# A change to a kernel

A Trainium2 kernel in Tile. Each change is traced through the code before it is run; then its result is given, and at the end why.

## The inputs

From the reference program:

~~~python
D_MODEL = 1024
BATCH = 1
SEQ = 4096
DEPTH = 1
CHUNK = 64
Q_BLOCK = 128
EPS = 1e-6
N_HEADS_A = 8
N_KV_A = 2
HEAD_DIM = 64
ROT_DIM = HEAD_DIM // 4
ROPE_THETA = 500000.0
N_IDX_HEADS = 8
IDX_DIM = 32
IDX_ROT_DIM = IDX_DIM // 4
TOPK_MAX = 256
WIDTH_A = N_HEADS_A * HEAD_DIM
POOL_WINDOWS = (2, 4, 8, 16)
N_POOL_GROUPS = 4
POOL_GROUP_DIM = 128
WIDTH_B = N_POOL_GROUPS * POOL_GROUP_DIM
N_BRANCHES = 2
SPLIT_SIZES = (
    WIDTH_A,
    N_KV_A * HEAD_DIM,
    N_KV_A * HEAD_DIM,
    N_IDX_HEADS * IDX_DIM,
    IDX_DIM,
    N_IDX_HEADS,
    WIDTH_A,
    WIDTH_B,
    WIDTH_B,
    N_BRANCHES * D_MODEL,
)
D_IN = int(sum(SPLIT_SIZES))
SPLIT_POINTS = [int(s) for s in np.cumsum(SPLIT_SIZES)[:-1]]
kernel_name = "hybrid_dsa_pool_gated_block"
_drawn_inputs = setup_inputs
def setup_inputs(seed: int = 0) -> dict:
    key = jax.random.key(seed)
    ks = jax.random.split(key, 13)
    f32 = jnp.float32
    x = jax.random.normal(ks[0], (BATCH, SEQ, D_MODEL), f32)
    offsets = jax.random.randint(ks[1], (BATCH, 1), 0, 100000, dtype=jnp.int32)
    positions = (jnp.arange(SEQ, dtype=jnp.int32)[None, :] + offsets).astype(jnp.int32)
    norm_g = 1.0 + 0.02 * jax.random.normal(ks[2], (DEPTH, D_MODEL), f32)
    w_in = jax.random.normal(ks[3], (DEPTH, D_MODEL, D_IN), f32) * D_MODEL ** -0.5
    merge_bias = 0.02 * jax.random.normal(ks[4], (DEPTH, N_BRANCHES, D_MODEL), f32)
    q_norm_g = 1.0 + 0.02 * jax.random.normal(ks[5], (DEPTH, HEAD_DIM), f32)
    k_norm_g = 1.0 + 0.02 * jax.random.normal(ks[6], (DEPTH, HEAD_DIM), f32)
    pool_w = jax.random.normal(ks[7], (DEPTH, N_POOL_GROUPS, POOL_GROUP_DIM, POOL_GROUP_DIM), f32) * POOL_GROUP_DIM ** -0.5
    pool_scale = 1.0 + 0.1 * jax.random.normal(ks[8], (DEPTH, WIDTH_B), f32)
    w_branch_a = jax.random.normal(ks[9], (DEPTH, WIDTH_A, D_MODEL), f32) * WIDTH_A ** -0.5
    w_branch_b = jax.random.normal(ks[10], (DEPTH, WIDTH_B, D_MODEL), f32) * WIDTH_B ** -0.5
    w_out = jax.random.normal(ks[11], (DEPTH, D_MODEL, D_MODEL), f32) * D_MODEL ** -0.5
    return {"x": x, "positions": positions, "norm_g": norm_g, "w_in": w_in,
            "merge_bias": merge_bias, "q_norm_g": q_norm_g, "k_norm_g": k_norm_g,
            "pool_w": pool_w, "pool_scale": pool_scale, "w_branch_a": w_branch_a,
            "w_branch_b": w_branch_b, "w_out": w_out}
def setup_inputs(seed=0):
    import zlib
    import numpy as np
    out = dict(_drawn_inputs(seed))
    spreads = {}
    factors = {'norm_g': 5.536, 'merge_bias': 8.0, 'q_norm_g': 8.0, 'k_norm_g': 8.0}
    for name, (base, spread) in spreads.items():
        noise = np.random.default_rng([zlib.crc32(name.encode()), seed]).standard_normal(out[name].shape)
        drawn = base * np.exp(spread * noise) if base else spread * noise
        out[name] = __import__('jax').numpy.asarray(drawn.astype(out[name].dtype))
    for name, factor in factors.items():
        out[name] = (out[name] * factor).astype(out[name].dtype)
    return out
~~~

## The kernel

This version passes the check below. Parts that the changes do not touch are left out, as marked.

~~~python
import math
from contextlib import ExitStack
from statistics import NormalDist
import numpy as np
import concourse.bass as bass
import concourse.tile as tile
from concourse import mybir
F32 = mybir.dt.float32
F32R = mybir.dt.float32r
BF = mybir.dt.bfloat16
I32 = mybir.dt.int32
U8 = mybir.dt.uint8
AF = mybir.ActivationFunctionType
OP = mybir.AluOpType
AX = mybir.AxisListType
PSUM = bass.MemoryType.PSUM
DRAM = bass.MemoryType.DRAM
S, D, P = 4096, 1024, 128
NB = S // P
KT = D // P
CH = 512
NCH = S // CH
EPS = 1e-6
C_Q, C_K, C_V, C_QI, C_KI, C_WI = 0, 512, 640, 768, 1024, 1056
C_ZA, C_U, C_ZB, C_GA, C_GB = 1064, 1576, 2088, 2600, 3624
NROW = 1064
INV_FREQ = [1.0, 0.1939227432012558, 0.03760603070259094, 0.007292664609849453,
            0.0014142135623842478, 0.00027424818836152554, 5.3182957344688475e-05,
            1.0313385246263351e-05,
            1.0, 0.03760603070259094, 0.0014142135623842478, 5.3182957344688475e-05]
# ... lines 31 to 36 stand in the diff
SGN = 1
WR = 2
WWAIT = 5
RL = 4
RLAG = 1
CHN = 4.0
SLK = 0.3
BKE = 2.0
BKA = 1.5
BKD = 3.0
PSS = 0.2
AHEAD = 0.03
def bc(ap, shape):
    return ap.to_broadcast(shape)
class K:
    def __init__(self, tc, a):
        self.tc, self.nc, self.a = tc, tc.nc, a
        self.es = ExitStack()
        self.cp = self.es.enter_context(tc.tile_pool(name="consts", reuse_waits="tile", bufs=1))
        self.dp = self.es.enter_context(tc.tile_pool(name="scratch", bufs=1, space=DRAM))
    def consts(self):
        nc, cp, a = self.nc, self.cp, self.a
        self.esi = ExitStack()
        ci = self.ci = self.esi.enter_context(self.tc.tile_pool(name="constsi", reuse_waits="tile", bufs=1))
        self.flag = cp.tile([P, NB], F32, name="flag")
        self.es1 = ExitStack()
        c1 = self.es1.enter_context(self.tc.tile_pool(name="consts1", reuse_waits="tile", bufs=1))
        ii = c1.tile([P, P], I32, name="ii")
        nc.gpsimd.iota(ii, pattern=[[1, P]], base=0, channel_multiplier=-1)
        self.ident = cp.tile([P, P], F32, name="ident")
        nc.vector.tensor_scalar(self.ident, ii, 0.0, None, op0=OP.is_equal)
        self.kis = ci.tile([P, S], F32R, name="kis")
        self.wi = ci.tile([P, NB, 8], F32, name="wi")
        self.qn2 = ci.tile([P, NB, 9], F32, name="qn2")
        self.cst = cp.tile([P, a["cst"].shape[1]], F32, name="cst")
# ... lines 72 to 74 left out
    def tables(self, pt):
        nc, a = self.nc, self.a
        with self.tc.tile_pool(name="prep", reuse_waits="tile", bufs=1) as sp:
            rows = sp.tile([28, P], F32, name="rows")
            nc.sync.dma_start(rows[0:8], a["norm_g"].rearrange("o (t p) -> (o t) p", p=P))
            nc.sync.dma_start(rows[8:24], a["merge_bias"].rearrange("o b (t p) -> (o b t) p", p=P))
            nc.sync.dma_start(rows[24:28], a["pool_scale"].rearrange("o (t p) -> (o t) p", p=P))
# ... lines 82 to 84 left out
            nc.sync.dma_start(gq[:, 0], bass.AP(tensor=a["q_norm_g"].tensor, offset=a["q_norm_g"].offset,
                                                ap=[[0, P], [1, 64]]))
            nc.sync.dma_start(gq[:, 1], bass.AP(tensor=a["k_norm_g"].tensor, offset=a["k_norm_g"].offset,
                                                ap=[[0, P], [1, 64]]))
            nc.sync.dma_start(self.cst, a["cst"])
            nc.vector.tensor_scalar(self.gqk[:, 0:8], bc(gq[:, 0:1], [P, 8, 64]), 0.125, None, op0=OP.mult)
            nc.vector.tensor_copy(self.gqk[:, 8:10], bc(gq[:, 1:2], [P, 2, 64]))
            pos_f = sp.tile([NB, P], F32, name="pos_f")
            nc.vector.tensor_copy(pos_f, pos_i)
            nc.tensor.transpose(pt[:, 0:28], rows, self.ident[:28, :28])
            nc.tensor.transpose(pt[:, 32:64], pos_f, self.ident[:NB, :NB])
            nc.vector.tensor_copy(self.col, pt[:, 0:28])
            pos = sp.tile([P, NB], F32, name="pos")
            nc.vector.tensor_copy(pos, pt[:, 32:64])
            sh = [P, NB, 12]
            ang = sp.tile(sh, F32, name="ang")
            nc.vector.tensor_tensor(ang, bc(pos[:, :, None], sh), bc(self.cst[:, None, 0:12], sh), op=OP.mult)
# ... lines 102 to 108 left out
            nc.vector.tensor_tensor(nl, n, nh, op=OP.subtract)
# ... lines 110 to 123 left out
    def rsqrt(self, pool, v, shape):
# ... lines 125 to 128 left out
        nc.vector.reciprocal(y, t)
# ... lines 130 to 133 left out
    def mm3(self, out, lh, ll, rh, rl, kt):
        nc = self.nc
        for k in range(kt):
            nc.tensor.matmul(out, lh(k), rh(k), start=(k == 0), stop=False)
            nc.tensor.matmul(out, lh(k), rl(k), start=False, stop=False)
            nc.tensor.matmul(out, ll(k), rh(k), start=False, stop=(k == kt - 1))
    def phase1(self):
        nc, tc, a = self.nc, self.tc, self.a
        self.rowD = self.dp.tile([S, NROW], F32, name="rowD")
# ... lines 143 to 145 left out
        with ExitStack() as es:
            sp = es.enter_context(tc.tile_pool(name="p1", reuse_waits="tile", bufs=2))
            esx = ExitStack()
            xp = esx.enter_context(tc.tile_pool(name="p1x", reuse_waits="tile", bufs=2, side="right"))
            wp = es.enter_context(tc.tile_pool(name="p1w", reuse_waits="tile", bufs=1))
            pp = es.enter_context(tc.tile_pool(name="p1ps", reuse_waits="tile", bufs=2, space=PSUM))
            X, H, M, R, W = {}, {}, {}, {}, {}
            gn = xp.tile([P, D], F32, name="gn", bufs=1)
            def ep():
                esx.close()
                self.esr = ExitStack()
                self.early = self.esr.enter_context(tc.tile_pool(name="a2e", reuse_waits="tile", bufs=2, side="right"))
# ... lines 158 to 161 left out
            def stats(t):
                rs = sp.tile([P, 1], F32, name="rs", bufs=3)
                sq = xp.tile([P, D], BF, name="sq")
                nc.scalar.activation(sq, X[t], AF.Square, accum_out=rs)
# ... lines 166 to 168 left out
            def transp(t, f):
# ... lines 170 to 172 left out
                pt = pp.tile([P, 4, P], F32, name="pt")
                for k in range(4):
                    c = (f * 4 + k) * P
                    nc.tensor.transpose(pt[:, k], X[t][:, c:c + P], self.ident)
                s = slice(f * 4, f * 4 + 4)
                nc.scalar.activation(h[:, s], pt, AF.Copy)
                nc.vector.tensor_tensor(l[:, s], pt, h[:, s].bitcast(F32), op=OP.subtract)
# ... lines 180 to 182 left out
            def project(t, key, c0=0, c1=None):
                if t not in M:
                    M[t] = (pp.tile([P, 1024], F32, name="ma"), pp.tile([P, 512], F32, name="mb"))
# ... lines 186 to 191 left out
            def evac(t):
                ma, mb = M.pop(t)
                r = sp.tile([P, NROW], F32, name="row", bufs=3)
                qk = ma[:, 0:640].rearrange("p (h d) -> p h d", d=64)
                sq = sp.tile([P, 10, 64], F32, name="sqk")
                nc.scalar.activation(sq, qk, AF.Square)
# ... lines 198 to 202 left out
                nc.vector.tensor_tensor(rq, qk, bc(ss[:, :, None], [P, 10, 64]), op=OP.mult)
                nc.scalar.activation(r[:, 640:768], ma[:, 640:768], AF.Copy)
                nc.scalar.activation(r[:, 768:NROW], mb[:, 0:296], AF.Copy)
                nc.gpsimd.tensor_tensor(rq, rq, self.gqk, op=OP.mult)
                ri = r[:, 768:1056].rearrange("p (h d) -> p h d", d=32)
                for v, h, half, o in ((rq, 10, 8, 0), (ri, 9, 4, 8)):
                    sh = [P, h, 2, half]
                    x12 = v[:, :, 0:2 * half].rearrange("p h (s e) -> p h s e", s=2)
                    mc = sp.tile(sh, F32, name=f"mc{half}")
                    ms = sp.tile(sh, F32, name=f"ms{half}")
                    cos = self.trig[:, t, None, None, o:o + half]
                    sin = self.trig[:, t, None, None, 12 + o:12 + o + half]
                    nc.gpsimd.tensor_tensor(mc, x12, bc(cos, sh), op=OP.mult)
                    nc.gpsimd.tensor_tensor(ms, x12, bc(sin, sh), op=OP.mult)
                    nc.gpsimd.tensor_tensor(x12[:, :, 0], mc[:, :, 0], ms[:, :, 1], op=OP.subtract)
                    nc.gpsimd.tensor_tensor(x12[:, :, 1], ms[:, :, 0], mc[:, :, 1], op=OP.add)
                nc.sync.dma_start(self.rowD[t * P:(t + 1) * P], r)
                R[t] = r
            def index_key(t):
                r = R.pop(t)
# ... lines 223 to 227 left out
                nc.gpsimd.tensor_copy(k4, bc(r[:, None, C_KI:C_KI + 32], [P, 4, 32]))
                pk = pp.tile([P, 4, P], F32, name="pt")
                nc.tensor.transpose(pk[:, 0], k4.rearrange("p r d -> p (r d)"), self.ident)
                ks = self.kis[:, t * P:(t + 1) * P]
                nc.scalar.activation(ks, pk[:, 0], AF.Copy)
                for p0 in (32, 96):
                    nc.vector.tensor_tensor(ks[p0:p0 + 32], pk[p0:p0 + 32, 0], ks[p0:p0 + 32].bitcast(F32),
                                            op=OP.subtract)
            def weights(key, c0, w):
# ... lines 237 to 240 left out
                for o in range(0, w, 128):
# ... lines 242 to 244 left out
                    todo.append((slice(o, e), raw[:, :, :e - o]))
                def part():
                    q, r = todo.pop(0)
                    nc.scalar.activation(hi[:, :, q], r, AF.Copy)
                    nc.vector.tensor_tensor(lo[:, :, q], r, hi[:, :, q].bitcast(F32), op=OP.subtract)
# ... lines 250 to 261 left out
            pg = pp.tile([P, 1024], F32, name="ma")
            for f in range(2):
                fs = slice(f * 512, f * 512 + 512)
                nc.tensor.matmul(pg[:, fs], one, grow[:, fs], start=True, stop=True)
            nc.scalar.activation(gn, pg, AF.Copy)
# ... lines 267 to 290 left out
            self.tables(pp.tile([P, 512], F32, name="pt"))
# ... lines 292 to 335 left out
    def split(self, pool, src, shape, name, bufs=2):
# ... lines 337 to 342 left out
    def guess(self, room, pc):
# ... lines 344 to 353 left out
        ks = take(1)
        nc.vector.tensor_reduce(ks, self.qn2[:, :, 8], axis=AX.X, op=OP.add)
        ones = take(P)
        nc.vector.memset(ones, 1.0 / (S * 32))
        nc.tensor.matmul(pc, ones, ks, start=True, stop=True)
# ... lines 359 to 375 left out
        nc.scalar.activation(sd, sd, AF.Sqrt, scale=m2)
        nc.vector.tensor_scalar(sd, sd, 1e-20, None, op0=OP.max)
        nc.vector.reciprocal(t, sd)
        for _ in range(3):
# ... lines 380 to 391 left out
    def phase_index(self):
# ... lines 393 to 398 left out
        es = ExitStack()
        sp = es.enter_context(tc.tile_pool(name="a2", reuse_waits="tile", bufs=2))
        rp = es.enter_context(tc.tile_pool(name="a2r", reuse_waits="tile", bufs=1))
        pp = es.enter_context(tc.tile_pool(name="a2ps", reuse_waits="tile", bufs=2, space=PSUM))
# ... lines 403 to 416 left out
        now = 0
        pend = []
        def later(n, f, *args):
            pend.append((now + n, f, args))
        def due():
            for x in [x for x in pend if x[0] <= now]:
                pend.remove(x)
                x[1](*x[2])
# ... lines 425 to 428 left out
        Q = {}
        def prep(b):
            q = sp.tile([P, 256], F32, name="qi")
            nc.sync.dma_start(q, self.rowD[b * P:(b + 1) * P, C_QI:C_QI + 256])
            t = sp.tile([P, 8, P], F32R, name="qT")
            yield
            q4 = [sp.tile([P, 4, 4, 32], F32, name="q4", bufs=2) for _ in range(2)]
            for f in range(2):
                nc.gpsimd.tensor_copy(q4[f], bc(q[:, f * P:(f + 1) * P].rearrange("p (h d) -> p h d", d=32)
                                                [:, :, None, :], [P, 4, 4, 32]))
                use("pool", 1.1)
            yield
            yield
            for f in range(2):
                yield
                pt = pp.tile([P, 4, P], F32, name="pt", bufs=1)
                for h in range(4):
                    nc.tensor.transpose(pt[:, h], q4[f][:, h].rearrange("p r d -> p (r d)"), self.ident)
                tp = use("pe", 0.44)
                yield
                sl = t[:, f * 4:f * 4 + 4]
                use("dve", 0.6, use("act", 0.48, tp) + 0.2)
                nc.scalar.activation(sl, pt, AF.Copy)
                v.tensor_tensor(sl[64:], pt[64:], sl[64:].bitcast(F32), op=OP.subtract)
            Q[b] = t
        def scores(b):
            L = P * (b + 1)
            acc = where[b]
            t = Q.pop(b)
            last = 8 * (-(-L // 1024))
            def piece(o, h):
                n = min(1024, L - o)
                ps = pp.tile([P, 1024], F32, name="ps")
# ... lines 462 to 464 left out
                tp = use("pe", n * 0.42e-3, ps_free[-2])
                me = len(ps_free)
                ps_free.append(tp + 1.2)
                def relu():
                    rl = sp.tile([P, 1024], F32, name="rl", bufs=RL)
# ... lines 470 to 504 left out
        def topk(g):
# ... lines 506 to 508 left out
            T = sp.tile([P, 8], F32, name="tk_t")[:, :n]
# ... lines 510 to 534 left out
            for i in range(7):
                SG = {}
                for j, b in enumerate(g):
                    L = P * (b + 1)
                    sg = SG[b] = sp.tile([P, S], mybir.dt.float8e4, name="sg", bufs=SGN)
                    for e, o in enumerate(range(0, L, EV)):
                        m = min(EV, L - o)
                        nc.scalar.activation(sg[:, o:o + m], where[b][:, o:o + m], AF.Sign, bias=T[:, j:j + 1],
                                             scale=-1.0, accum_out=s4[:, e, j:j + 1], saturate=False)
# ... lines 544 to 590 left out
        def finish(b, j, sg, T, ss):
            L = P * (b + 1)
            acc = where[b]
            n_p = -(-L // 1024)
# ... lines 595 to 600 left out
                z = sp.tile([P, 1024], F32, name="rl", bufs=RL)
# ... lines 602 to 607 left out
            sel = sp.tile([P, 4], F32, name="sel")
# ... lines 609 to 614 left out
            for p in range(n_p):
                o = p * 1024
                n = min(1024, L - o)
                bt = sp.tile([P, 1024], BF, name="bt", bufs=2)
# ... lines 619 to 636 left out
        def pool(c, g, pu, pz):
# ... lines 638 to 644 left out
            def sums():
                nc.gpsimd.tensor_copy(halo[g], u[:, w2:])
                use("pool", 0.2 + 0.62 * (g + 1))
                cur, lo, sh = u, 0, 1
                for i in range(g + 1):
                    nx = sp.tile([P, 16 + w2], F32, name=f"s{i % 2}", bufs=PB)
                    nc.gpsimd.tensor_tensor(nx[:, lo + sh:], cur[:, lo + sh:], cur[:, lo:16 + w2 - sh], op=OP.add)
                    cur, lo, sh = nx, lo + sh, sh * 2
                if c == 0:
                    nc.gpsimd.tensor_tensor(cur[:, 16:32], cur[:, 16:32], self.cst[:, 32 + 16 * g:48 + 16 * g],
                                            op=OP.mult)
                zs = sp.tile([P, w2], F32, name="zsm", bufs=3)
                v.tensor_tensor(zs, pz, sg, op=OP.mult)
                use("dve", 0.4)
                later(2, mean, cur, zs)
# ... lines 660 to 674 left out
            def mix(ph, pl, zs):
                pm = pp.tile([P, w2], F32, name="pd", bufs=3)
# ... lines 677 to 679 left out
            def scale(pm, zs):
# ... lines 681 to 724 left out
        def weight(s, m):
            def parts():
                raw = raws.pop((s, m))
                hi = self.early.tile([P, KT, P], F32R, name="wgh", bufs=5)
                lo = self.early.tile([P, KT, P], F32R, name="wgl", bufs=5)
                nc.scalar.activation(hi, raw, AF.Copy)
                use("act", 0.95)
                W[s, m] = (hi, lo)
                later(1, rest, raw, hi, lo)
            def rest(raw, hi, lo):
                nc.gpsimd.tensor_tensor(lo, raw, hi.bitcast(F32), op=OP.subtract)
# ... lines 736 to 738 left out
            later(1 if m < 2 else WWAIT, parts)
        def due_all():
            nonlocal now
            while pend:
                due()
                now += 1
        def load_b(pool, c):
            out = []
            for i in range(2):
                t = pool.tile([P, 4, CH], F32R, name=f"h{i}", bufs=1)
                nc.sync.dma_start(t.bitcast(F32), self.bD[i][:, :, c * CH:(c + 1) * CH].rearrange("k p n -> p k n"))
                out.append(t)
# ... lines 751 to 757 left out
        def project_b(s):
            G = []
            todo = [self.gD[8 + m, :, c * CH:(c + 1) * CH] for c in range(S // CH) for m in range(8)]
            for c in range(S // CH):
                if c + 1 < S // CH:
                    chunk(s, c + 1)
                bh, bl = H.pop((s, c))
                for m in range(8):
                    while len(G) < 3 and todo:
                        d = todo.pop(0)
                        G.append((d, sp.tile([P, CH], F32, name="sgm", bufs=SGB)))
                        nc.sync.dma_start(G[-1][1], d)
                    dst, gb = G.pop(0)
                    pd = pp.tile([P, CH], F32, name="pd", bufs=3)
                    wh, wl = (w[:, 4 * (m % 2):4 * (m % 2) + 4] for w in W[s, m // 2])
                    for k in range(4):
# ... lines 774 to 776 left out
                        if k == 1:
                            yield
# ... lines 779 to 782 left out
                    later(1, out)
                    yield
        def dense():
            for s, mine in enumerate(sweeps):
                if mine[0][0] == "y":
                    yield from project_b(s)
                    continue
                nxt = len(sweeps[s + 1]) if s + 1 < len(sweeps) else 0
                for c in range(S // w2):
                    if c + 1 < S // w2:
                        chunk(s, c + 1)
                    elif nxt:
                        chunk(s + 1, 0)
                    hh, hl = H.pop((s, c))
                    pu = None
                    for m, (kind, i) in enumerate(mine):
                        pd = pp.tile([P, w2], F32, name="pd", bufs=3)
                        wh, wl = W[s, m]
                        for k in range(KT):
# ... lines 802 to 805 left out
                            if k == 3:
                                yield
                        if kind == "u":
                            pu = pd
                        elif kind == "zb":
                            later(1, pool, c, i, pu, pd)
                        else:
                            later(1, gate, c, kind, i, pd)
                        if c == S // w2 - 1 and m < nxt:
                            weight(s + 1, m)
                        if c == S // w2 - 2 and m < 2 and nxt:
                            fetch(s + 1, m)
                        yield
        def slot(i):
            g = groups[i] if i < len(groups) else []
            q = groups[i - 1] if i > 0 else []
            L = sum(P * (b + 1) for b in g)
            n = sum(8 * -(-P * (b + 1) // 1024) for b in g)
            l = sum(P * (b + 1) for b in q)
            ve = n * 0.15 + L * 8 * 1.04e-3 + l * 3.2e-3 + (18 if q else 0) + 2 * len(q)
            sc = n * 0.05 + L * 8 * 0.834e-3 + 7 * (l * 0.834e-3 + 0.28 * evals(q)) + 1.0 * len(g)
# ... lines 827 to 832 left out
        slots = [slot(i) for i in range(len(groups) + 1)]
        total_t = sum(slots)
        di = dense()
        first = prep(order[0])
        for halves in range(8):
            now += 1
            due()
            next(di)
            next(first, None)
        self.guess(ring[:, RING - 1200:], pp.tile([P, w2], F32, name="pd", bufs=3)[:, 0:1])
        for _ in first:
            pass
        nxt = order[1:]
        ahead = iter(())
# ... lines 847 to 850 left out
        for i, t in enumerate(slots):
            chain = ahead
            ahead = topk(groups[i]) if i < len(groups) else None
            if ahead:
                next(ahead)
            wait = set(groups[i - 1]) if i > 0 else set()
            g = groups[i] if i < len(groups) else []
            total = sum(8 * (-(-P * (b + 1) // 1024)) for b in g)
            done = 0
            def walk():
                for b in g:
                    c = nxt.pop(0) if nxt else None
                    pr = prep(c) if c is not None else iter(())
                    n_s = 8 * (-(-P * (b + 1) // 1024))
                    d = 0
                    for j, _ in enumerate(scores(b)):
                        while d < 8 * (j + 1) / n_s:
                            next(pr, None)
                            d += 1
                        yield
            sc = walk()
            want = (max(rl_free), "act") if i > 0 else None
            while want or done < total:
                now += 1
                due()
                pe = clk["pe"]
                if wait <= ready:
                    while want and want[0] <= max(pe, clk[want[1]]) + SLK and clk[want[1]] <= pe + BKE:
                        want = next(chain, None)
                k = 0
                while done < total and k < 2 and ps_free[-2] <= clk["pe"] + PSS and clk["act"] <= pe + BKA and \
                        clk["dve"] <= pe + BKD and past + t * done / total <= total_t * (halves / 1024 + AHEAD):
                    done += 1
                    k += 1
                    next(sc)
                if next(di, 0) is None:
# ... lines 887 to 890 left out
            for _ in sc:
                pass
            past += t
        for _ in di:
            now += 1
            due()
        due_all()
        es.close()
        self.esr.close()
        self.phase_exact()
        self.esi.close()
    def phase_exact(self):
        nc, tc, a = self.nc, self.tc, self.a
        with ExitStack() as es:
            sp = es.enter_context(tc.tile_pool(name="x", reuse_waits="tile", bufs=1))
            pp = es.enter_context(tc.tile_pool(name="xps", reuse_waits="tile", bufs=1, space=PSUM))
            one = sp.tile([P, 1], F32, name="one")
            nc.vector.memset(one, 1.0)
            pc = pp.tile([1, NB], F32, name="pc")
            nc.tensor.matmul(pc, one, self.flag, start=True, stop=True)
            cnt = sp.tile([1, NB + 1], I32, name="cnt")
            tot = sp.tile([1, 1], F32, name="tot")
            nc.vector.tensor_reduce(tot, pc, axis=AX.X, op=OP.add)
            nc.vector.tensor_copy(cnt[:, 0:NB], pc)
            nc.vector.tensor_copy(cnt[:, NB:NB + 1], tot)
            total = nc.values_load(cnt[0:1, NB:NB + 1], min_val=0, max_val=S)
            with tc.If(total > 0):
                with tc.For_i(2, NB) as b:
                    nb = nc.values_load(cnt[0:1, bass.ds(b, 1)], min_val=0, max_val=P)
                    with tc.If(nb > 0):
                        self.exact_block(b)
    def exact_block(self, b):
        nc, tc, a = self.nc, self.tc, self.a
        v = nc.vector
        with ExitStack() as es:
            sp = es.enter_context(tc.tile_pool(name="xb", reuse_waits="tile", bufs=1))
            pp = es.enter_context(tc.tile_pool(name="xbps", reuse_waits="tile", bufs=1, space=PSUM))
            row = self.rowD.rearrange("(t p) c -> t p c", p=P)[bass.ds(b, 1)].rearrange("t p c -> (t p) c")
# ... lines 929 to 931 left out
            nc.sync.dma_start(lim, a["cst"][:, 96 + 7 * NB:96 + 8 * NB][:, bass.ds(b, 1)])
            q4 = sp.tile([P, 8, 4, 32], F32, name="q4")
            nc.gpsimd.tensor_copy(q4, bc(q[:, 0:256].rearrange("p (h d) -> p h d", d=32)[:, :, None, :], [P, 8, 4, 32]))
            t = sp.tile([P, 8, P], F32R, name="t")
            for f in range(2):
                pt = pp.tile([P, 4, P], F32, name="pt")
                for h in range(4):
                    nc.tensor.transpose(pt[:, h], q4[:, f * 4 + h].rearrange("p r d -> p (r d)"), self.ident)
                sl = t[:, f * 4:f * 4 + 4]
                nc.scalar.activation(sl, pt, AF.Copy)
                v.tensor_tensor(sl[64:], pt[64:], sl[64:].bitcast(F32), op=OP.subtract)
            acc = sp.tile([P, S], F32, name="acc")
            work = sp.tile([P, S], F32, name="work")
            for p in range(4):
# ... lines 946 to 949 left out
                v.tensor_scalar(acc[:, o:o + 1024], key, lim, -3e38, op0=OP.is_ge, op1=OP.mult)
                sm = sp.tile([P, 1024], F32, name="sm")
                for h in range(8):
                    ps = pp.tile([P, 1024], F32, name="ps", bufs=2)
                    for s in range(0, 1024, 512):
                        nc.tensor.matmul(ps[:, s:s + 512], t[:, h], self.kis[:, o + s:o + s + 512], start=True,
                                         stop=True)
                    rl = sp.tile([P, 1024], F32, name="rl", bufs=2)
                    nc.scalar.activation(rl, ps, AF.Relu)
                    w = q[:, C_WI - C_QI + h:C_WI - C_QI + h + 1]
                    if h == 0:
                        v.tensor_scalar(sm, rl, w, None, op0=OP.mult)
                    else:
                        v.scalar_tensor_tensor(sm, rl, w, sm, op0=OP.mult, op1=OP.add)
                v.tensor_tensor(acc[:, o:o + 1024], acc[:, o:o + 1024], sm, op=OP.add)
            v.tensor_copy(work, acc)
            m8 = sp.tile([P, 8], F32, name="m8")
            for _ in range(32):
                v.max(m8, work)
                v.match_replace(out=work, in_to_replace=m8, in_values=work, imm_value=-3.3e38)
            v.tensor_tensor(work, work, acc, op=OP.is_equal)
            bt = sp.tile([P, S], BF, name="bt")
            v.tensor_scalar(bt, work, -1e30, None, op0=OP.mult)
            nc.sync.dma_start(self.biasD[bass.ds(b, 1)].rearrange("t p c -> (t p) c"), bt)
    def phase_attention(self):
        nc, tc, a = self.nc, self.tc, self.a
        self.oD = self.dp.tile([4, P, S], F32, name="oD")
        es = ExitStack()
# ... lines 978 to 1114 stand in the diff
        es = ExitStack()
        sp = es.enter_context(tc.tile_pool(name="c", reuse_waits="tile", bufs=2))
        wp = es.enter_context(tc.tile_pool(name="cw", reuse_waits="tile", bufs=1))
        pp = es.enter_context(tc.tile_pool(name="cps", reuse_waits="tile", bufs=2, space=PSUM))
        v = nc.vector
        w2 = 2 * P
        A, Y = {}, {}
        def load(c):
            cs = slice(c * w2, (c + 1) * w2)
            A[c] = []
            for kk in range(4):
                o = sp.tile([P, w2], F32, name="o", bufs=3)
                nc.sync.dma_start(o, self.oD[kk, :, cs])
                z = sp.tile([P, w2], F32, name="z", bufs=3)
                nc.sync.dma_start(z, self.gD[16 + kk, :, cs])
                v.tensor_tensor(o, o, z, op=OP.mult)
                A[c].append(self.split(sp, o, [P, w2], "a", bufs=8))
        wa_h = wp.tile([P, 4, D], F32R, name="wah")
        wa_l = wp.tile([P, 4, D], F32R, name="wal")
        wo_h = wp.tile([P, KT, D], F32R, name="woh")
        wo_l = wp.tile([P, KT, D], F32R, name="wol")
        def put(h, l, k, rows):
            raw = sp.tile([P, D], F32, name="raw", bufs=4)
            for p0, r0, n, src in rows:
                nc.sync.dma_start(raw[p0:p0 + n], src[r0:r0 + n])
            nc.scalar.activation(h[:, k], raw, AF.Copy)
            v.tensor_tensor(l[:, k], raw, h[:, k].bitcast(F32), op=OP.subtract)
        def branch(c):
            cs = slice(c * w2, (c + 1) * w2)
            Y[c] = []
            for m in range(8):
# ... lines 1146 to 1149 left out
                ms = slice(m * P, (m + 1) * P)
                pa = pp.tile([P, w2], F32, name="pa", bufs=4)
# ... lines 1152 to 1155 left out
                Y[c].append(self.split(sp, ga, [P, w2], "y", bufs=17))
                yield
        def project(c):
            for t in range(2):
                rows = slice(c * w2 + t * P, c * w2 + (t + 1) * P)
                for f in range(2):
                    fs = slice(f * 512, f * 512 + 512)
                    x = sp.tile([P, 512], F32, name="x", bufs=3)
                    nc.sync.dma_start(x, a["x"][0, rows, fs])
                    po = pp.tile([P, 512], F32, name="po")
                    ts = slice(t * P, (t + 1) * P)
                    self.mm3(po, lambda k: Y[c][k][0][:, ts], lambda k: Y[c][k][1][:, ts], lambda k: wo_h[:, k, fs],
                             lambda k: wo_l[:, k, fs], KT)
                    v.tensor_tensor(x, po, x, op=OP.add)
                    nc.sync.dma_start(a["out"][0, rows, fs], x)
                    yield
        n_c = S // w2
        for kk in range(4):
            src = a["w_branch_a"][0]
            put(wa_h, wa_l, kk, [(0, kk * 64, 64, src), (64, 256 + kk * 64, 64, src)])
        load(0)
        for _ in branch(0):
            pass
        load(1)
        for k in range(KT):
            put(wo_h, wo_l, k, [(0, k * P, P, a["w_out"][0])])
        for c in range(n_c):
            b = branch(c + 1) if c + 1 < n_c else iter(())
            if c + 2 < n_c:
                load(c + 2)
            next(b, None)
            for _ in project(c):
                next(b, None)
# ... lines 1189 to 1195 stand in the diff
    for g in range(4):
        w = 2 << g
        c[:, 32 + 16 * g:48 + 16 * g] = [w / min(t + 1, w) for t in range(16)]
    nd = NormalDist()
    target = 252.5
    for b in range(2, NB):
        for half in range(2):
            n = P * b + 64 * (half + 1)
            z = nd.inv_cdf(1 - target / n)
            v = (z - 0.08, (z * z - 1) / 6, z / 3, (target / n) / nd.pdf(z), P * (b + 1) / 2 + target,
# ... lines 1206 to 1211 stand in the diff
def kernel(x, positions, norm_g, w_in, merge_bias, q_norm_g, k_norm_g, pool_w, pool_scale,
           w_branch_a, w_branch_b, w_out):
    import concourse.bacc as bacc
    from concourse.bass_utils import run_bass_kernel_spmd
    values = (x, positions, norm_g, w_in, merge_bias, q_norm_g, k_norm_g, pool_w, pool_scale,
              w_branch_a, w_branch_b, w_out)
    arrays = {n: np.ascontiguousarray(v) for n, v in zip(NAMES, values)}
    arrays["cst"] = cst_array()
    nc = bacc.Bacc("TRN2", target_bir_lowering=False, num_devices=1)
    a = {n: nc.dram_tensor(n, v.shape, mybir.dt.from_np(v.dtype), kind="ExternalInput").ap()
         for n, v in arrays.items()}
    a["out"] = nc.dram_tensor("out", x.shape, F32, kind="ExternalOutput").ap()
    with tile.TileContext(nc) as tc:
        k = K(tc, a)
        with k.es:
            k.consts()
            k.phase1()
            k.phase_index()
            k.phase_attention()
            k.phase_out()
    r = run_bass_kernel_spmd(nc, [arrays], core_ids=[0])
    return r.results[0]["out"]
~~~

## The check

Each version is built for the chip and then run in the instruction-level simulator with its race detector on. The run must end, and the outputs must be finite and agree with the reference within bounds. A version can fail by a data race, a semaphore race, a deadlock, NaN or inf, wrong values, a read of memory that it has not written, or a refusal by the build. The simulator fills memory that was never written with NaN and refuses most reads of bytes that still belong to an earlier tile. Tile gives a tile its slot at its first write; tiles of one tag take their slots in the order in which the code first writes them, while other ready work may be reordered; a deadlock over slots is found when the kernel is built.

## Change 1, to the kernel above

~~~diff
--- before.py
+++ after.py
@@ -31,6 +31,19 @@
 TWO_PI = (6.28125, 0.0019350051879882812, 3.019813448190689e-07, 1.0253376606378076e-11)
 MAGIC = 12582912.0
 LAG = 2
+SB = 3
+TB = 5
+FL = 4
+FB = 0
+FD = 4
+FE = 2
+AL = 4
+AP = 6
+AD = 10
+SPD = 1
+QB = 4
+BB = 3
+BTL = 5
 EV = 2048
 PB = 1
 SGB = 4
@@ -978,137 +991,229 @@
         sp = es.enter_context(tc.tile_pool(name="b", reuse_waits="tile", bufs=2))
         rp = es.enter_context(tc.tile_pool(name="br", reuse_waits="tile", bufs=1))
         pp = es.enter_context(tc.tile_pool(name="bps", reuse_waits="tile", bufs=1, space=PSUM))
-        ks = [rp.tile([P, S], F32R, name=f"ks{g}") for g in range(2)]
+        es.enter_context(tc.manual_schedule())
+        v, act, pe = nc.vector, nc.scalar, nc.tensor
+        ks = rp.tile([P, 2, S], F32R, name="ks")
+        k2 = rp.tile([P, 2, S], F32R, name="k2")
         vv = rp.tile([P, NB, 128], F32, name="vv")
-        v = nc.vector
-        Q, BI, ST = {}, {}, {}
-        def prep(b):
+        id4 = rp.tile([P, 4, P], BF, name="id4")
+        v.tensor_copy(id4, bc(self.ident[:, None, :], [P, 4, P]))
+        ones = rp.tile([P, 64], F32, name="ones")
+        v.memset(ones, 1.0)
+        sel = self.cst[:, 96 + 8 * NB:96 + 8 * NB + 4]
+        units = [(b, half) for b in range(NB) for half in range(2)]
+        flat = [(u, kt) for u, (b, _) in enumerate(units) for kt in range(b + 1)]
+        L_, Q, BI, BT, MX, T, ACC, PV = {}, {}, {}, {}, {}, {}, {}, {}
+        pend = []
+        step = 0
+        def st():
+            return pp.tile([P, 4, P], F32, name="st", bufs=SB)
+        def later(n, f, *args):
+            pend.append((step + n, f, args))
+        def due():
+            for x in [x for x in pend if x[0] <= step]:
+                pend.remove(x)
+                x[1](*x[2])
+        def load(b):
             rows = slice(b * P, (b + 1) * P)
             L = P * (b + 1)
-            bt = sp.tile([P, S], BF, name="bias")
+            qk = sp.tile([P, 640], F32, name="qk")
+            nc.sync.dma_start(qk, self.rowD[rows, 0:640])
+            nc.sync.dma_start(vv[:, b], self.rowD[rows, C_V:C_V + 128])
+            bt = sp.tile([P, S], BF, name="bias", bufs=BB)
             if b < 2:
                 nc.gpsimd.memset(bt[:, :L], 0.0)
                 nc.gpsimd.memset(bt[0:64, L - 64:L], -1e30)
             else:
                 nc.sync.dma_start(bt[:, :L], self.biasD[b, :, :L])
             BI[b] = bt
-            qk = sp.tile([P, 640], F32, name="qk")
-            nc.sync.dma_start(qk, self.rowD[rows, 0:640])
-            nc.sync.dma_start(vv[:, b], self.rowD[rows, C_V:C_V + 128])
             q2 = sp.tile([P, 10, 2, 64], F32, name="q2", bufs=1)
             nc.gpsimd.tensor_copy(q2, bc(qk.rearrange("p (h d) -> p h d", d=64)[:, :, None, :], [P, 10, 2, 64]))
-            pt = pp.tile([P, 4, P], F32, name="pt", bufs=3)
+            L_[b] = q2
+        def prep(b):
+            rows = slice(b * P, (b + 1) * P)
+            q2 = L_.pop(b)
+            pt = st()
             for g in range(2):
-                nc.tensor.transpose(pt[:, g], q2[:, 8 + g].rearrange("p r d -> p (r d)"), self.ident)
-            for g in range(2):
-                kt = ks[g][:, rows]
-                nc.scalar.activation(kt, pt[:, g], AF.Copy)
-                v.tensor_tensor(kt[64:], pt[64:, g], kt[64:].bitcast(F32), op=OP.subtract)
-            qh = sp.tile([P, 8, P], F32R, name="qh")
-            ql = sp.tile([P, 8, P], F32R, name="ql")
+                pe.transpose(pt[:, g], q2[:, 8 + g].rearrange("p r d -> p (r d)"), self.ident)
+            kt = ks[:, :, rows]
+            act.activation(kt, pt[:, 0:2], AF.Copy)
+            act.activation(k2[0:64, :, rows], pt[0:64, 0:2], AF.Copy)
+            act.activation(k2[64:68, :, rows], bc(sel[64:68, 0:2][:, :, None], [4, 2, P]), AF.Copy)
+            v.tensor_tensor(kt[64:], pt[64:, 0:2], kt[64:].bitcast(F32), op=OP.subtract)
+            qh = sp.tile([P, 8, P], F32R, name="qh", bufs=QB)
+            ql = sp.tile([P, 8, P], F32R, name="ql", bufs=QB)
+            Q[b] = (qh, ql)
             for f in range(2):
-                pt = pp.tile([P, 4, P], F32, name="pt", bufs=3)
+                pt = st()
                 for h in range(4):
-                    nc.tensor.transpose(pt[:, h], q2[:, f * 4 + h].rearrange("p r d -> p (r d)"), self.ident)
+                    pe.transpose(pt[:, h], q2[:, f * 4 + h].rearrange("p r d -> p (r d)"), self.ident)
                 sl = slice(f * 4, f * 4 + 4)
-                nc.scalar.activation(qh[:, sl], pt, AF.Copy)
-                v.tensor_tensor(ql[:, sl], pt, qh[:, sl].bitcast(F32), op=OP.subtract)
-            Q[b] = (qh, ql)
-        def logits(b, half):
+                act.activation(qh[:, sl], pt, AF.Copy)
+                v.tensor_tensor(ql[0:64, sl], pt[0:64], qh[0:64, sl].bitcast(F32), op=OP.subtract)
+        def flip(b, k0):
+            if k0 == 0:
+                BT[b] = sp.tile([P, NB, P], BF, name="bT")
+            n = min(FL, b + 1 - k0)
+            pt = st().rearrange("p j q -> p (j q)").bitcast(BF).rearrange("p (k q) -> p k q", q=P)
+            for i in range(n):
+                pe.transpose(pt[:, i], BI[b][:, (k0 + i) * P:(k0 + i + 1) * P], id4[:, 0])
+            act.activation(BT[b][:, k0:k0 + n], pt[:, 0:n], AF.Copy)
+        def maxima(u):
+            b, half = units[u]
             L = P * (b + 1)
-            qh, ql = Q[b]
-            heads = (2 * half, 2 * half + 1, 4 + 2 * half, 5 + 2 * half)
-            tiles = {}
-            rl = sp.tile([P, 4], F32, name="rl")
-            for j, h in enumerate(heads):
+            qh = Q[b][0]
+            mf = sp.tile([P, 4], F32, name="mf", bufs=4)
+            n_c = -(-L // 1024)
+            for j in range(4):
+                h = 2 * half + j % 2 + 4 * (j // 2)
                 mx = sp.tile([P, 4], F32, name="mx", bufs=4)
-                ll = sp.tile([P, 4], F32, name="ll", bufs=4)
-                n_c = -(-L // 1024)
                 for c in range(n_c):
                     o = c * 1024
                     n = min(1024, L - o)
                     ps = pp.tile([P, 1024], F32, name="ps", bufs=2)
                     for s in range(0, n, 512):
                         e = min(n, s + 512)
-                        kk = ks[h // 4][:, o + s:o + e]
-                        nc.tensor.matmul(ps[:, s:e], qh[:, h], kk, start=True, stop=False)
-                        nc.tensor.matmul(ps[:, s:e], ql[:, h], kk, start=False, stop=True)
-                    if c % 2 == 0:
-                        tiles[j, c // 2] = sp.tile([P, 2048], F32, name="S", bufs=12)
-                    st = tiles[j, c // 2]
-                    q = (c % 2) * 1024
-                    v.tensor_tensor_reduce(out=st[:, q:q + n], in0=ps[:, :n], in1=BI[b][:, o:o + n], scale=1.0,
+                        pe.matmul(ps[:, s:e], qh[:, h], ks[:, j // 2, o + s:o + e], start=True, stop=True)
+                    jk = sp.tile([P, 1024], BF, name="jk")
+                    v.tensor_tensor_reduce(out=jk[:, :n], in0=ps[:, :n], in1=BI[b][:, o:o + n], scale=1.0,
                                            scalar=-3e38 if c == 0 else mx[:, c - 1:c], op0=OP.add, op1=OP.max,
-                                           accum_out=mx[:, c:c + 1])
-                    yield n * 0.85e-3
-                v.tensor_scalar(mx[:, n_c - 1:n_c], mx[:, n_c - 1:n_c], -1.0, None, op0=OP.mult)
-                n_p = -(-L // 2048)
-                for p in range(n_p):
-                    n = min(2048, L - p * 2048)
-                    st = tiles[j, p]
-                    nc.scalar.activation(st[:, :n], st[:, :n], AF.Exp, bias=mx[:, n_c - 1:n_c],
-                                         accum_out=ll[:, p:p + 1])
-                if n_p == 2:
-                    v.tensor_tensor(ll[:, 0:1], ll[:, 0:1], ll[:, 1:2], op=OP.add)
-                v.reciprocal(rl[:, j:j + 1], ll[:, 0:1])
-            ST[b, half] = (tiles, rl)
-        cnt = [0]
-        def values(b, half):
-            tiles, rl = ST.pop((b, half))
-            pv = pp.tile([P, 2 * P], F32, name="pv")
-            late = []
-            for kt in range(b + 1 + LAG):
-                if kt <= b:
-                    o = (kt % 16) * P
-                    pt = pp.tile([P, 4, P], F32, name="pt", bufs=3)
-                    for j in range(4):
-                        nc.tensor.transpose(pt[:, j], tiles[j, kt // 16][:, o:o + P], self.ident)
-                    tt = sp.tile([P, 4, P], F32, name="tt", bufs=4)
-                    cnt[0] += 5
-                    if cnt[0] >= 8:
-                        cnt[0] -= 8
-                        nc.scalar.activation(tt, pt, AF.Copy)
-                    else:
-                        v.tensor_copy(tt, pt)
-                    late.append((kt, tt))
-                    yield 0.5
-                if len(late) > (LAG if kt <= b else 0):
-                    k, tp = late.pop(0)
-                    for g in range(2):
-                        nc.tensor.matmul(pv[64 * g:64 * g + 64], vv[:, k, 64 * g:64 * g + 64], tp[:, 2 * g:2 * g + 2],
-                                         start=(k == 0), stop=(k == b))
-                    yield 0.41
-            pr = pp.tile([P, 4, P], F32, name="pt", bufs=3)
+                                           accum_out=mf[:, j:j + 1] if c == n_c - 1 else mx[:, c:c + 1])
+                    yield (j * L + o + n) / (4 * L)
+            MX[u] = mf
+        def spread(u):
+            b, half = units[u]
+            pm = st()
+            pe.matmul(pm[64:68, 0], MX.pop(u), self.ident, start=True, stop=True)
+            ql = Q[b][1].rearrange("p (g h) q -> p g h q", g=2)
+            for i in range(2):
+                act.activation(ql[64:68, :, 2 * half + i], bc(pm[64:68, 0:1], [4, 2, P]), AF.Copy,
+                               scale=sel[64:68, 2 + i:3 + i])
+        def logits(u, kt):
+            b, half = units[u]
+            qh, ql = Q[b]
+            o = slice(kt * P, (kt + 1) * P)
+            s = st()
+            on = (kt + 1) * FB // 16 > kt * FB // 16
+            for g in range(2):
+                hs = slice(4 * g + 2 * half, 4 * g + 2 * half + 2)
+                out = s[:, 2 * g:2 * g + 2]
+                pe.matmul(out, ks[:, g, o], qh[:, hs], start=True, stop=False)
+                pe.matmul(out, k2[0:68, g, o], ql[0:68, hs], start=False, stop=not on)
+            mask = bc(BT[b][:, kt:kt + 1], [P, 4, P])
+            if kt % 2 == 0:
+                T[u, kt // 2] = sp.tile([P, 2, 4, P], F32, name="tt", bufs=TB)
+            t = T[u, kt // 2][:, kt % 2]
+            if on:
+                pe.matmul(s, id4[:, 0], mask, start=False, stop=True)
+                act.activation(t, s, AF.Exp)
+            else:
+                v.tensor_tensor(t, s, mask, op=OP.add)
+                act.activation(t, t, AF.Exp)
+            p = kt // 2
+            if kt % 2 == 1 and p > 0:
+                if p == 1:
+                    ACC[u] = sp.tile([P, 2, 4, P], F32, name="acc")
+                first = T[u, 0] if p == 1 else ACC[u]
+                nc.gpsimd.tensor_tensor(ACC[u], first, T[u, p], op=OP.add)
+        def values(u, kt):
+            b, half = units[u]
+            if kt == 0:
+                PV[u] = pp.tile([P, 2, P], F32, name="pv")
+            pv = PV[u]
+            t = T[u, kt // 2][:, kt % 2]
+            for g in range(2):
+                pe.matmul(pv[64 * g:64 * g + 64], vv[:, kt, 64 * g:64 * g + 64], t[:, 2 * g:2 * g + 2],
+                          start=(kt == 0), stop=(kt == b))
+            if kt == b:
+                ov = sp.tile([P, 2, P], F32, name="ov")
+                act.activation(ov, pv, AF.Copy)
+                del PV[u]
+                later(FD, sums, u, ov)
+        def sums(u, ov):
+            b, half = units[u]
+            n = b + 1
+            parts = []
+            if n >= 4:
+                parts += [ACC[u][:, 0], ACC[u][:, 1]]
+            elif n >= 2:
+                parts += [T[u, 0][:, 0], T[u, 0][:, 1]]
+            if n % 2:
+                parts.append(T[u, n // 2][:, 0])
+            ps = st()
+            for i, x in enumerate(parts):
+                for g in range(2):
+                    pe.matmul(ps[64 * g:64 * g + 64, 0:2], ones, x[:, 2 * g:2 * g + 2], start=(i == 0),
+                              stop=(i == len(parts) - 1))
+            sm = sp.tile([P, 2, P], F32, name="sm")
+            act.activation(sm, ps[:, 0:2], AF.Copy)
+            for p in range((n + 1) // 2):
+                del T[u, p]
+            ACC.pop(u, None)
+            later(FE, inverse, u, ov, sm)
+        def inverse(u, ov, sm):
+            pt = st()
+            for i in range(2):
+                pe.transpose(pt[:, i], sm[:, i], self.ident)
+            rl = sp.tile([P, 2, 2], F32, name="rl")
+            v.reciprocal(rl, pt[:, 0:2].rearrange("p i (g d) -> p i g d", g=2)[:, :, :, 0])
             r4 = sp.tile([P, 2, 2, 64], F32, name="r4")
-            nc.gpsimd.tensor_copy(r4, bc(rl.rearrange("p (g i) -> p i g", g=2)[:, :, :, None], [P, 2, 2, 64]))
+            act.activation(r4, bc(rl[:, :, :, None], [P, 2, 2, 64]), AF.Copy)
+            later(FE, close, u, ov, r4)
+        def close(u, ov, r4):
+            b, half = units[u]
+            pt = st()
             for i in range(2):
-                nc.tensor.transpose(pr[:, i], r4[:, i].rearrange("p g d -> p (g d)"), self.ident)
-            rr = sp.tile([P, 2, P], F32, name="rr")
-            nc.scalar.activation(rr, pr[:, 0:2], AF.Copy)
-            ot = sp.tile([P, 2, P], F32, name="ot")
-            v.tensor_tensor(ot, pv.rearrange("p (i q) -> p i q", i=2), rr, op=OP.mult)
+                pe.transpose(pt[:, i], r4[:, i].rearrange("p g d -> p (g d)"), self.ident)
+            v.tensor_tensor(ov, pt[:, 0:2], ov, op=OP.mult)
             for i in range(2):
-                nc.sync.dma_start(self.oD[2 * half + i, :, b * P:(b + 1) * P], ot[:, i])
-        units = [(b, half) for b in range(NB) for half in range(2)]
-        prep(0)
-        for _ in logits(0, 0):
-            pass
-        for i, (b, half) in enumerate(units):
-            nxt = units[i + 1] if i + 1 < len(units) else None
-            if half == 0 and b + 1 < NB:
-                prep(b + 1)
-            gen = logits(*nxt) if nxt else iter(())
-            tot = 4 * P * (nxt[0] + 1) * 0.85e-3 if nxt else 1
-            done, have = 0.0, 0.0
-            for w in values(b, half):
-                done += w
-                while have < tot * done / (0.91 * (b + 1)):
-                    x = next(gen, None)
-                    if x is None:
-                        break
-                    have += x
-            for _ in gen:
-                pass
+                nc.sync.dma_start(self.oD[2 * half + i, :, b * P:(b + 1) * P], ov[:, i])
+        flips = [(sum(2 * (x + 1) for x in range(b)) + k0, b, k0) for b in range(NB) for k0 in range(0, b + 1, FL)]
+        state = {"u": -1, "f": 1.0, "gen": None, "load": 0, "prep": 0, "flip": []}
+        def loaded(b):
+            while state["load"] <= min(b, NB - 1):
+                x = state["load"] - BB
+                if x >= 0 and (flips and flips[0][1] <= x or state["u"] + state["f"] < 2 * x + 2):
+                    break
+                load(state["load"])
+                state["load"] += 1
+        def ahead(i):
+            now = units[flat[max(i, 0)][0]][0]
+            u = flat[min(i + AL + AP, len(flat) - 1)][0]
+            b = min(units[min(u + 1, len(units) - 1)][0], now + QB - 1)
+            loaded(b)
+            while state["prep"] <= b and state["prep"] < state["load"]:
+                prep(state["prep"])
+                state["prep"] += 1
+            u = flat[min(i + AL + AP + AD, len(flat) - 1)][0]
+            loaded(min(units[min(u + 1, len(units) - 1)][0], state["prep"]))
+        def reach(i):
+            if i >= len(flat):
+                goal = len(units)
+            else:
+                u, kt = flat[i]
+                goal = u + 1 + (kt + 1) / (units[u][0] + 1)
+            while state["u"] + state["f"] < goal - 1e-9 and not (state["u"] == len(units) - 1 and state["f"] >= 1):
+                if state["f"] >= 1:
+                    state["u"] += 1
+                    state["f"] = 0.0
+                    state["gen"] = maxima(state["u"])
+                state["f"] = next(state["gen"])
+                if state["f"] >= 1:
+                    next(state["gen"], None)
+                    later(SPD, spread, state["u"])
+        n = len(flat)
+        for step in range(-AL, n + LAG + FD + 2 * FE + 1):
+            if step < n:
+                ahead(step)
+                reach(step + AL)
+            while flips and flips[0][0] <= step + BTL:
+                flip(*flips.pop(0)[1:])
+            due()
+            if 0 <= step < n:
+                logits(*flat[step])
+            if 0 <= step - LAG < n:
+                values(*flat[step - LAG])
         es.close()
     def phase_out(self):
         nc, tc, a = self.nc, self.tc, self.a
@@ -1189,7 +1294,7 @@
                 next(b, None)
         es.close()
 def cst_array():
-    c = np.zeros((P, 96 + 8 * NB), np.float32)
+    c = np.zeros((P, 100 + 8 * NB), np.float32)
     c[:, 0:12] = np.array(INV_FREQ, np.float32)
     c[:, 12:21] = np.arange(9)
     c[:, 21:30] = np.arange(9) - 1
@@ -1206,6 +1311,9 @@
                  P * (b + 1) / 2 - target, -2.0 ** -100 * (1 + (n + 1) * 2.0 ** -23), n)
             for i, x in enumerate(v):
                 c[64 * half:64 * half + 64, 96 + NB * i + b] = x
+    for j in range(4):
+        c[64 + j, 96 + 8 * NB + j // 2] = 1
+        c[64 + j, 98 + 8 * NB + j % 2] = -1
     return c
 NAMES = ("x", "positions", "norm_g", "w_in", "merge_bias", "q_norm_g", "k_norm_g", "pool_w", "pool_scale",
          "w_branch_a", "w_branch_b", "w_out")
~~~

### Trace

1. The diff, in order.
 - Hunk 1 adds the constants, among them `SB = 3`, `TB = 5`, `FL = 4`, `FB = 0`, `FD = 4`, `FE = 2`, `AL = 4`, `QB = 4`, `BB = 3`, `BTL = 5`.
 - Hunk 2 rewrites attention under `tc.manual_schedule()`. Logits are computed transposed (keys on partitions). Maxima come first and enter through rows 64 to 67 of `k2` and `ql`. The PSUM tags are `st`, `ps`, `pv`. The SBUF tags of `sp` are `qk`, `bias`, `q2`, `qh`, `ql`, `bT`, `mf`, `mx`, `jk`, `tt`, `acc`, `ov`, `sm`, `rl`, `r4`.
 - Hunks 3 and 4 widen `cst` to 356 columns and fill the selector in rows 64 to 67.

2. Is there PSUM room? `st` takes 3 banks, `ps` takes 2 x 2 = 4 and `pv` takes 1. That makes 8 of 8.

3. SBUF bytes per partition.
 - `rp`: 32768 + 32768 + 16384 + 1024 + 256 = 83200.
 - `sp`: qk 5120, bias 24576, q2 5120, qh 16384, ql 16384, bT 16384, jk 4096, tt 20480, acc 8192, ov 2048, sm 2048, r4 2048, small tiles about 320. That is 123200.
 - Together 206400. The old phase held about 205120.
 - The limit is about 212,800. flag, ident and cst add 2080. Lines 72 to 74, which place `trig` (3072) and `gqk` (2560), are left out. Both are read only in phase 1, but their pool cannot be seen.

4. Does the max subtraction pair the right rows? `c[64 + j, 96 + 8 * NB + j // 2] = 1` makes `k2` row 64+j one for g = j//2. `ql` row 64+j gets `pm * sel[.., 2+i]`, which is minus the max where i = j%2. `maxima` uses h = 2*half + j%2 + 4*(j//2), the same head. An approximate max cancels, because numerator and sum use the same exponentials. `ql` and `k2` are read only on 0:68, and all those rows are written: 0:64 in `prep`, 64:68 by `spread` and the `sel` copy.

5. Accumulation bits. In `logits`, g = 0 finishes both matmuls before g = 1 starts in the same bank, so the second clear harms nothing. The third matmul under `on` would overwrite the g = 0 half, but `FB = 0` makes `on` false for every kt. In `values` and `sums`, the two g groups lie on partitions 0:64 and 64:128. The Trainium skill's PSUM page makes the cleared zone bank x written quadrants, so they are independent.

6. `flip`: the bf16 transpose goes into a bf16 view of one bank, four blocks of 128 with unit step and even runs. The first write and the read cover the same `n` blocks.

7. Sums by n. n=1 gives `T[u,0][:,0]`; n=2 gives both halves; n=3 adds `T[u,1][:,0]`; n=4 gives both halves of `ACC`; n=5 adds `T[u,2][:,0]`. Every key tile is counted once.

8. Slot order for `tt` (5 slots). The flat list is u0 at 0, u1 at 1, u2 at 2 and 3, u3 at 4 and 5, u4 at 6 to 8, u5 at 9 to 11, u6 at 12 to 15. First writes fall at steps 0, 1, 2, 4, 6, 8, 9, 11, 12, 14. `sums(u)` runs at last step + 2 + 4. The sixth tile, at 8, needs u0's sums at 6. The tenth, at 14, needs `T[4,0]`, read at 8 + 6 = 14, and `due()` comes before `logits`. It fits.

9. `q2` has one slot, and `loaded(2)` writes it for blocks 0 to 2 before `prep(0)` reads it. Does this block? The GpSimd copy for block 1 waits on TensorE transposes in `prep(0)`, which need only block 0's copy. These need nothing that stands behind the waiting copy, so no cycle closes under per-engine order. Similarly the third `bT` is first written by ScalarE at step 1 (position 6 - 5). It waits for the VectorE add of `logits(1, 0)` in that step. Between them stand at most one `spread` and the logits `st` tile, so three `st` slots suffice.

10. `r4` is written at last + 8 and read at last + 10: u0 8 to 10, u1 9 to 11, u2 at 11. Two slots hold. `sm` is u0 6 to 8, u1 7 to 9, u2 at 9, after `due()` has run u1's `inverse` queued earlier. The pend list keeps queue order: u1's `inverse` is appended at step 7 and u2's `sums` at step 5, so at step 9 `sums(2)` is emitted first. By then u0's `sm` is free, and the third tile needs only that one.

11. `ov` is `sp.tile([P, 2, P], F32, name="ov")`, so it takes the pool's `bufs=2`. It is first written in `values` at last + 2 by `act.activation(ov, pv, AF.Copy)`. It is last used in `close` at last + 2 + 4 + 2 + 2 = last + 10 by the multiply and the two `dma_start` reads.
 - u0: written at step 2, closed at step 10.
 - u1: written at step 3, closed at step 11.
 - u2 (last step 3): written at step 5.
 The third write needs u0's slot five steps before `close(0)` is emitted.

12. Does it close into a cycle? `close(0)` needs `r4`, a ScalarE write of step 8. That needs `sm`, a ScalarE write of step 6. Both stand behind the ScalarE write of u2's `ov` at step 5. The skill's TensorE page gives ScalarE a strict FIFO. With each engine's instructions kept as written, ScalarE waits on its own later instructions. Could a scheduler move `sm` and `r4` ahead of `ov(2)`? In ordinary reordering it could, since they need only `st` and `T` slots. `manual_schedule()` by its name takes that freedom away, though the Trainium skill does not say what it does.

13. Is this only a start-up matter? For n=4 units, u+2's `ov` comes at u's +8, when `close(u)` is already emitted by `due()`. The shortage is confined to the first few blocks, which is enough. The guards in `loaded` and `QB` protect `bias` and `qh`; nothing guards `ov`.

14. Weighing. Arithmetic, bits and the other tags close. Space depends on left-out lines but is likely to fit. The `ov` ring has two slots for three live tiles by step 5, and the freeing chain passes twice through the engine that waits. The likely first failure is a deadlock over slots found at build. The doubt is whether manual scheduling really pins ScalarE's order.

Verdict before the run: it deadlocks (chance of passing: 36 in 100).

### Result

The version deadlocked.

~~~text
DeadlockException: Deadlock detected!
Tile ov_30455 (needed by I-30456, InstActivation from kernel.py::1130) is waiting for a slot of tag 'ov' (without tag= or offset=, a tile's tag is its name) of pool 'b' (bufs=2); all of that tag's slots are held by ov_30396, ov_30413.
Tile st_30492 (needed by I-30493, InstMatmult from kernel.py::1146) is waiting for a slot of tag 'st' (without tag= or offset=, a tile's tag is its name) of pool 'bps' (bufs=3); all of that tag's slots are held by st_30457, st_30466, st_30473.
If the tiles on a line above must be live at the same time, raise bufs= for their tag or give some of them another tag.
  line 1332, in kernel: with tile.TileContext(nc) as tc:
~~~

## Trying a fix

Steps 11 to 13 found this fault. The message's first line is their `ov` ring: two slots, held by `ov_30396` and `ov_30413`, with `ov_30455` waiting. Its `st` line, three of three held, follows from the stalled ScalarE. Step 11's dates make four tiles live at step 7, so `ov` needs four slots.

~~~diff
--- before.py
+++ after.py
@@ -1127,5 +1127,5 @@
                           start=(kt == 0), stop=(kt == b))
             if kt == b:
-                ov = sp.tile([P, 2, P], F32, name="ov")
+                ov = sp.tile([P, 2, P], F32, name="ov", bufs=4)
                 act.activation(ov, pv, AF.Copy)
                 del PV[u]
~~~

Writes fall at steps 2, 3, 5, 7, 10, 13 and closes at 10, 11, 13, 15. At step 10 `due()` emits the first close before `values` writes the fifth tile, so four slots hold; later units are longer. Recounted, `tt`, `acc`, `sm` and `r4` also fit. Two more slots cost 2048 bytes: 208448 for the two pools, 210528 with the known constants, under about 212,800. Unprinted constants, or wrong values so far hidden by the deadlock, are the remaining risk. Chance of passing: 77 in 100.

The patched version passed the check.

The pass confirms that four `ov` slots end the deadlock and that the outputs agree with the reference within the check's bounds in the simulator; the patched version was not run on a chip. It cures the fault: every delay and overlap stays, for 2048 bytes per partition. "Step 11's dates" stop at u2; the fourth live tile at step 7 is u3's, dated in the forecast. No other tag needed mending for the check.

## Why change 1 failed

By the check's rules a tile takes its slot at its first write, and tiles of one tag are first written in code order. So, where each engine's order is kept, as under `manual_schedule()` here, `bufs` must cover every unit written before the oldest one closes, unless no part of the freeing chain stands behind the waiting write. The old code wrote and used `ot` within one `values` call, so no delayed `close` held its two slots.

On a chip. The build stops while the instructions are being ordered, so no program exists and nothing reaches a chip.

The trace in hindsight. One clause is false. Step 10 first says that the third `sm` is written after `due()` has run u1's `inverse`; its next sentences put this right, and the conclusion stands. Step 13's + 8 is right only if it counts from u's own `ov` write: u5 writes at 13, and at 21 `due()` emits its `close` before u7's write. Counted from the last step, as step 10 counts, both come at + 10. From u6, the first n=4 unit, u8's write comes one step later still, because u8 has n=5. The shortage does end within the first blocks: u6 still writes at 17, before u4 closes at 18.

Steps 11 and 12 decided it and hold. The message shows the knot one link earlier, at an `st` tile that the trace did not name. That `manual_schedule()` pins ScalarE's order was a guess from the name; the deadlock bears it out for this case. Step 3 rests on left-out lines for `trig` and `gqk`; the patched version built with 2048 bytes more. Step 8's count of five `tt` slots agrees with the pass.

To carry over. When a software pipeline defers a tile's release by fixed steps, count that tile and the later units whose first write comes before its release, at the place where the units are shortest. If the count exceeds the tag's `bufs`, check whether the releasing chain stands behind the waiting write on an engine whose order is kept.
